# A change to a kernel

A Trainium2 kernel in Tile for eight cores. Each change is traced through the code before it is run; then its result is given, and at the end why.

## The inputs

From the reference program:

~~~python
D_MODEL = 1024
BATCH = 1
SEQ = 256
DEPTH = 4
N_MIXERS = 3
N_A = (DEPTH + 2) // 3
N_B = (DEPTH + 1) // 3
N_C = DEPTH // 3
CONV_WIDTH = 3
RET_HEADS = 4
RET_DK = D_MODEL // RET_HEADS
RET_DV = 2 * RET_DK
RET_VDIM = RET_HEADS * RET_DV
RET_CHUNK = 128
ROPE_BASE = 10000.0
SGU_HALF = 3 * D_MODEL
SGU_GROUPS = 4
SGU_GD = SGU_HALF // SGU_GROUPS
SGU_CHUNK = 128
N_EXPERTS = 16
N_GROUPS = 4
EXPERTS_PER_GROUP = N_EXPERTS // N_GROUPS
TOP_K = 2
D_EXPERT = D_MODEL // 2
PLE_DIM = 256
ALPHA = (2 * DEPTH) ** 0.25
BETA = (8 * DEPTH) ** -0.25
LN_EPS = 1e-5
kernel_name = "hybrid_conv_retention_sgu_moe_deepnorm"
_drawn_inputs = setup_float32
def setup_float32(seed: int = 0) -> dict:
    key = jax.random.key(0)
    ks = jax.random.split(key, 24)
    def nrm(k, shape, scale):
        return jax.random.normal(k, shape, jnp.float32) * scale
    return {
        "x": nrm(ks[0], (BATCH, SEQ, D_MODEL), 1.0),
        "p": nrm(ks[1], (DEPTH, BATCH, SEQ, PLE_DIM), 1.0),
        "a_w_in": nrm(ks[2], (N_A, D_MODEL, 3 * D_MODEL), D_MODEL ** -0.5),
        "a_conv_w": nrm(ks[3], (N_A, CONV_WIDTH, D_MODEL), CONV_WIDTH ** -0.5),
        "a_w_out": nrm(ks[4], (N_A, D_MODEL, D_MODEL), D_MODEL ** -0.5 * BETA),
        "b_w_in": nrm(ks[5], (N_B, D_MODEL, 2 * D_MODEL + 2 * RET_VDIM), D_MODEL ** -0.5),
        "b_w_out": nrm(ks[6], (N_B, RET_VDIM, D_MODEL), RET_VDIM ** -0.5 * BETA),
        "c_w_in": nrm(ks[7], (N_C, D_MODEL, 2 * SGU_HALF), D_MODEL ** -0.5),
        "c_ln_g": 1.0 + nrm(ks[8], (N_C, SGU_HALF), 0.02),
        "c_ln_b": nrm(ks[9], (N_C, SGU_HALF), 0.02),
        "c_w_s": nrm(ks[10], (N_C, SGU_GROUPS, SGU_CHUNK, SGU_CHUNK), 0.5 * SGU_CHUNK ** -0.5),
        "c_b_s": 1.0 + nrm(ks[11], (N_C, SGU_GROUPS, SGU_CHUNK), 0.1),
        "c_w_out": nrm(ks[12], (N_C, SGU_HALF, D_MODEL), SGU_HALF ** -0.5 * BETA),
        "router_w": nrm(ks[13], (D_MODEL, N_EXPERTS), D_MODEL ** -0.5),
        "router_b": nrm(ks[14], (N_EXPERTS,), 0.01),
        "moe_w_gate": nrm(ks[15], (DEPTH, N_EXPERTS, D_MODEL, D_EXPERT), D_MODEL ** -0.5),
        "moe_w_up": nrm(ks[16], (DEPTH, N_EXPERTS, D_MODEL, D_EXPERT), D_MODEL ** -0.5),
        "moe_w_down": nrm(ks[17], (DEPTH, N_EXPERTS, D_EXPERT, D_MODEL), D_EXPERT ** -0.5 * BETA),
        "ln_g": 1.0 + nrm(ks[18], (DEPTH, 2, D_MODEL), 0.02),
        "ln_b": nrm(ks[19], (DEPTH, 2, D_MODEL), 0.02),
        "ple_w_proj": nrm(ks[20], (DEPTH, PLE_DIM, D_MODEL), PLE_DIM ** -0.5),
        "ple_w_gate": nrm(ks[21], (DEPTH, D_MODEL, D_MODEL), D_MODEL ** -0.5),
        "ple_b_gate": nrm(ks[22], (DEPTH, D_MODEL), 0.02),
    }
def setup_float32(seed=0):
    import zlib
    import numpy as np
    out = dict(_drawn_inputs(seed))
    spreads = {}
    factors = {'c_ln_g': 26.394, 'c_ln_b': 22.346, 'ple_b_gate': 3.499}
    for name, (base, spread) in spreads.items():
        noise = np.random.default_rng([zlib.crc32(name.encode()), seed]).standard_normal(out[name].shape)
        drawn = base * np.exp(spread * noise) if base else spread * noise
        out[name] = __import__('jax').numpy.asarray(drawn.astype(out[name].dtype))
    for name, factor in factors.items():
        out[name] = (out[name] * factor).astype(out[name].dtype)
    return out
def setup_inputs():
    return {k: jnp.asarray(v).astype(jnp.bfloat16) for k, v in setup_float32(0).items()}
~~~

## The kernel

This version passes the check below. Parts that the changes do not touch are left out, as marked.

~~~python
import numpy as np
import ml_dtypes
import concourse.bass as bass
from concourse import mybir
BF = mybir.dt.bfloat16
F32 = mybir.dt.float32
HF = mybir.dt.float16
AF = mybir.ActivationFunctionType
ALU = mybir.AluOpType
DEPTH_DMA = 3
NSLOT = 14
PE, DV, AC, AT, X = "PE", "DVE", "ACT", "AT", "X"
XCH = 1.9
G8 = [list(range(8))]
DEPTH = 4
ALPHA = (2 * DEPTH) ** 0.25
EPS = 1e-5
ALL = ("core_a", "core_b", "hbm")
def input_shard_spec():
    return {
        "a_conv_w": (None, None, ALL),
        "a_w_out": (None, ALL, None),
# ... lines 23 to 38 left out
    sel = np.zeros((128, 16), np.float32)
# ... lines 40 to 62 left out
def kernel(tc, ins, outs):
    nc = tc.nc
    out = outs[0]
    V, S, T = nc.vector, nc.scalar, nc.tensor
# ... lines 67 to 71 left out
    vpid = nc.vector.partition_id()
    tpid = nc.tensor.partition_id()
    apid = nc.scalar.partition_id()
    from contextlib import ExitStack
    with ExitStack() as st:
        st.enter_context(nc.allow_low_precision(reason="row sums are kept in fp32 while summed, and rounded once"))
        cst = st.enter_context(tc.sbuf_pool(name="cst", bufs=1))
        wp = st.enter_context(tc.sbuf_pool(name="wp", bufs=NSLOT))
        act = st.enter_context(tc.sbuf_pool(name="act", bufs=1))
        psum = st.enter_context(tc.psum_pool(name="ps", bufs=4))
        cur = [0]
        def ps(shape, dt=F32, name="ps"):
            return psum.tile(shape, dt, tag=f"ps{cur[0]}", name=name)
        loads = []
        def load(dst, src, cost=0.79):
            d = nc.sync.dma_start(out=dst, in_=src)
            flight = 0.0
            for before, c_ in reversed(loads):
                flight += c_
                if flight > (3.0 if len(loads) < 40 else 2.2):
                    tc.add_manual_dep(d.ins, before.ins.name,
                                      mybir.DependencyInfo(mybir.DependencyClass.Sync, mybir.DependencyReason.DATA),
                                      reason="bound the loads in flight")
                    break
            loads.append((d, cost))
        sent = [None]
        def now_():
            return NOW
        NOW = [0]
        def exchange(dst, src, c, kind, **pat):
            with tc.collective(replica_groups=G8, shared_outs=[dst], sems=1, stream=f"{kind}{c}") as cc:
                n = cc.remote_dma_broadcast_einops(dst, src, remote_sem=cc.sems[0], **pat)
                print('XCH', src.tensor.name if hasattr(src,'tensor') else '', c, round(clock[0],2), list(nc.cur_bb.bb.instructions)[-1].name)
                cc.wait_inc(cc.sems[0], n, acquire=[dst])
                if sent[0] is not None:
                    tc.add_manual_dep(cc.last_trigger.ins, sent[0].ins.name,
                                      mybir.DependencyInfo(mybir.DependencyClass.NoSync, mybir.DependencyReason.DATA),
                                      reason="sends in the order written")
                sent[0] = cc.last_trigger
        xr = cst.tile([128, 2, 1024], BF, name="xr")
        x_in = ins["x"][0].rearrange("(c p) d -> p c d", p=128)
        nc.scalar.dma_start(out=xr[:, 0], in_=x_in[:, 0])
        misc = cst.tile([128, 400], BF, name="misc")
        nc.scalar.dma_start(out=misc[:], in_=misc_d[:, :])
        ident, sel, trilm, ones = misc[:, 0:128], misc[:, 128:144], misc[:, 144:272], misc[:, 272:400]
        bgr = cst.tile([10, 128], BF, name="bgr")
        nc.scalar.dma_start(out=bgr[0:4, :], in_=ins["ple_b_gate"][:, :])
        nc.scalar.dma_start(out=bgr[4:10, :], in_=ins["a_conv_w"].rearrange("l w c -> (l w) c"))
        epsr = cst.tile([1, 144], F32, name="epsr")
        nc.gpsimd.memset(epsr[:, 0:128], 1.0)
        nc.gpsimd.memset(epsr[:, 128:144], EPS)
        warm = cst.tile([128, 512], BF, name="warm")
        V.memset(warm[:], 1.0)
        identh = cst.tile([128, 128], HF, name="identh")
        aident = cst.tile([128, 128], F32, name="aident")
        amean = cst.tile([128, 128], F32, name="amean")
        selm = cst.tile([128, 8, 16], HF, name="selm")
        bgT = cst.tile([128, 10], F32, name="bgT")
        diag = cst.tile([128, 2, 3, 128], BF, name="diag")
        def warm_up(n):
            yield PE, 0.22 * n
            p_ = ps([128, 512])
            for _ in range(n):
                T.matmul(p_[:], lhsT=warm[:, 0:128], rhs=warm[:], start=True, stop=True)
        def own_residual(c):
            yield DV, 0.2
            xres[c] = act.tile([128, 8, 16], F32, tag=f"xres{c}", name=f"xres{c}")
            V.tensor_copy(out=xres[c][:], in_=xT[c][:, :, bass.ds(vpid * 16, 16)])
        xT = [None, None]
        xres = [None, None]
        def transpose_x(c):
# ... lines 143 to 147 left out
            xT[c] = act.tile([128, 8, 128], HF, tag=f"xT{c}", bufs=2, name=f"xT{c}")
            def other_half():
                yield AC, 0.5
                S.copy(out=xT[c][:, 4:8], in_=pt[:, 4:8])
# ... lines 152 to 154 left out
            yield o
            res_of[c] = spawn(own_residual(c))
        def conv_consts():
            yield AT, 12.6
            yield PE, 0.1
            pt = ps([128, 10], BF)
            T.transpose(pt[:], bgr[:], ident[0:10, 0:10])
            for sl in range(2):
# ... lines 163 to 170 left out
        def sum_consts():
            yield AT, 16.5
            yield DV, 0.5
            V.tensor_scalar(out=aident[:], in0=ident, scalar1=ALPHA, scalar2=None, op0=ALU.mult)
            V.tensor_scalar(out=amean[:], in0=ones, scalar1=-ALPHA, scalar2=None, op0=ALU.mult)
            V.tensor_scalar(out=selm[:], in0=sel.unsqueeze(1).to_broadcast([128, 8, 16]), scalar1=-1.0 / 1024, scalar2=None, op0=ALU.mult)
            yield AT, 22.0
            yield DV, 0.1
            V.tensor_copy(out=identh[:], in_=ident)
        zA = {}
        kqT = [None, None]
        vR = [None, None]
        def evict_half(rows, po, scale):
            if scale:
                yield scale[1]
            yield AC, 0.5
            S.activation(out=rows[:, 0:512], in_=po[:], func=AF.Copy, scale=scale[0][0][:, 0:1] if scale else 1.0, accum_out=rows[:, 1024:1025])
        def out_proj(z, wo, nk, c, nm, scale=None):
            po = [ps([128, 512]) for _ in range(2)]
            rows[c] = act.tile([128, 1026], HF, tag=f"rows{c}", name=nm)
            a = None
            for hh in range(2):
                yield PE, 0.265 * nk
                for b in range(nk):
                    T.matmul(po[hh][:], lhsT=z[:, b, :], rhs=wo[:, b, hh * 512:(hh + 1) * 512], start=(b == 0), stop=(b == nk - 1))
                if hh == 0:
                    a = spawn(evict_half(rows[c], po[0], scale))
            if scale:
                yield scale[1]
            yield DV, 0.72
            V.tensor_scalar(out=rows[c][:, 512:1024], in0=po[1][:], scalar1=scale[0][0][:, 0:1] if scale else 1.0, scalar2=0.0,
                            op0=ALU.mult, op1=ALU.add, accum_out=rows[c][:, 1025:1026])
            yield a
        def rs_sum(res, c):
            yield X, 0.1
            rv = act.tile([128, 1026], HF, tag=f"rv{c}", name="rv")
            exchange(rv[:], rows[c][:], c, "rs", rearrange="R (S i) f -> S (R i) f")
            yield X, XCH - 1.4
            yield DV, 0.25
            rsum = act.tile([128, 16], F32, tag=f"rsum{c}", name="rsum")
            V.tensor_reduce(out=rsum[:], in_=res()[:].rearrange("p m i -> p i m"), axis=mybir.AxisListType.X, op=ALU.add)
            yield PE, 0.5
            py = ps([128, 8, 16])
            T.matmul(py[:].rearrange("p m i -> p (m i)"), lhsT=aident[:], rhs=res()[:].rearrange("p m i -> p (m i)"), start=True, stop=False)
            T.matmul(py[:], lhsT=amean[:], rhs=rsum[:].unsqueeze(1).to_broadcast([128, 8, 16]), start=False, stop=False)
            yield X, 0.25
            yield PE, 0.31
            for q in range(2):
                T.matmul(py[:], lhsT=rv[:, 1024 + q:1025 + q].to_broadcast([128, 128]), rhs=selm[:], start=False, stop=False)
            for m in range(8):
                T.matmul(py[:, m, :], lhsT=rv[:, m * 128:(m + 1) * 128], rhs=sel, start=False, stop=(m == 7))
            return py
        I32 = mybir.dt.int32
        MAGIC = 0x5F3759DF
        def guess(y, e, halved):
            V.tensor_scalar(out=y[:].bitcast(I32), in0=e.bitcast(I32), scalar1=-0.5, scalar2=float(MAGIC - (0x800000 if halved else 0)),
                            op0=ALU.mult, op1=ALU.add)
        def rsqrt_rows(e, tag):
            y = act.tile([128, 1], F32, tag=f"rq{tag}", name="rq")
            t = act.tile([128, 1], F32, tag=f"ra{tag}", name="rqa")
            yield DV, 1.05
            guess(y, e, False)
            for step in (-3.0, -12.0):
                V.scalar_tensor_tensor(out=t[:], in0=y[:], scalar=e, in1=y[:], op0=ALU.mult, op1=ALU.mult)
                V.scalar_tensor_tensor(out=y[:], in0=t[:], scalar=step, in1=y[:], op0=ALU.add, op1=ALU.mult)
            return y
        def square(y2, py):
            yield AC, 0.2
            S.activation(out=y2[:], in_=py[:], func=AF.Square)
        def add_beta(h, y, bb):
            yield DV, 0.2
            V.tensor_tensor(out=h[:], in0=y[:], in1=bb, op=ALU.add)
        def layer_norm(py, l, w, c):
            o = l * 16 + w * 8
            gb = K["lnT"][:, o:o + 8].unsqueeze(2).to_broadcast([128, 8, 16])
            bb = K["lnT"][:, 64 + o:64 + o + 8].unsqueeze(2).to_broadcast([128, 8, 16])
            y2 = act.tile([128, 8, 16], BF, tag=f"y2{c}", name="y2")
            y = act.tile([128, 8, 16], F32, tag=f"y{c}", name="y")
            a = spawn(square(y2, py))
            yield PE, 0.05
            var = ps([128, 16])
# ... lines 252 to 258 left out
            n = lambda q: act.tile([128, 16], F32, tag=f"l{q}{c}", name=f"l{q}")
# ... lines 260 to 270 left out
            h16 = act.tile([128, 8, 16], HF, tag=f"h16{c}", name="h16")
            V.tensor_tensor(out=h16[:], in0=y[:], in1=bb, op=ALU.add)
            h = act.tile([128, 8, 16], F32, tag=f"h{c}{w}", name="h")
            return h, h16, spawn(add_beta(h, y, bb))
        def gather_T(h16, c):
            t = act.tile([128, 8, 8, 16], HF, tag=f"hT{c}", name=f"hT{c}")
            exchange(t[:].rearrange("p r k i -> p r (k i)"), h16[:].rearrange("p k i -> p (k i)"), c, "h", repeat="R p f -> S p R f")
            return t
        def mixer_a(l, c):
# ... lines 280 to 285 left out
            def gate(g):
                for k in range(8):
                    T.matmul(pg[:, g, :], lhsT=win[:, k, g, :], rhs=xT[c][:, k, :], start=(k == 0), stop=(k == 7))
            def late_gate():
                if first:
                    yield AT, 16.6
                yield PE, 0.53
                gate(0)
            if first:
# ... lines 295 to 300 left out
                gate(2)
                spawn(warm_up(4))
            else:
                gate(1)
                gate(2)
            lg = spawn(late_gate())
            if c == 0:
                zA[l] = act.tile([128, 258], HF, tag="zA", name="zA")
                nc.gpsimd.memset(zA[l][:, 0:2], 0.0)
            z, b0, sl = zA[l], c * 128, l // 3
            cc_ = act.tile([128, 128], F32, tag=f"cgate{c}", name="cgate")
            yield AC, 0.2
            S.copy(out=cc_[:], in_=pg[:, 1, :])
            yield DV, 0.33
            V.tensor_tensor(out=z[:, b0 + 2:b0 + 130], in0=pg[:, 2, :], in1=cc_[:], op=ALU.mult)
            mark(l)
            gate0 = act.tile([128, 128], F32, tag=f"ct{c}", name="ct")
            def gate_copy():
                yield lg
                yield AC, 0.2
                S.copy(out=gate0[:], in_=pg[:, 0, :])
            gc = spawn(gate_copy())
            yield PE, 0.2
            pc = ps([128, 128])
            for w in range(3):
                T.matmul(pc[:], lhsT=diag[:, sl, w, :], rhs=z[:, b0 + w:b0 + w + 128], start=(w == 0), stop=(w == 2))
            yield gc
            yield DV, 0.33
            zg = act.tile([128, 1, 128], HF, tag=f"zg{c}", name="zg")
            V.tensor_tensor(out=zg[:, 0, :], in0=pc[:], in1=gate0[:], op=ALU.mult)
            yield from out_proj(zg, wo[:].unsqueeze(1), 1, c, "rowsA")
        B = {}
        def b_consts():
            B["rope"] = cst.tile([128, 2, 2, 192], F32, name="rope")
            nc.sync.dma_start(out=B["rope"][:], in_=rope_d[bass.ds(spid % 2, 1)].rearrange("o p c a n -> (o p) c a n"))
            B["dec"] = cst.tile([128, 2, 64], F32, name="dec")
            nc.sync.dma_start(out=B["dec"][:], in_=dec_d[bass.ds(spid, 1)].rearrange("o p a n -> (o p) a n"))
            B["j"] = vpid % 2
            for c in range(2):
                B["zT", c] = cst.tile([128, 4, 128], HF, name=f"zTb{c}")
                nc.gpsimd.memset(B["zT", c][:], 0.0)
                B["sq", c] = cst.tile([128, 4, 128], BF, name=f"sqb{c}")
                nc.gpsimd.memset(B["sq", c][:], 0.0)
        def mixer_b(l, c):
            yield from need(("qk", l))
            yield PE, 1.6
            wqk, wv, wg, wo = W["qk", l], W["v", l], W["g", l], W["wo", l]
            xk, j = xT[c], B["j"]
            xq = [xk[:, k, bass.ds((tpid % 2) * 64, 64)] for k in range(8)]
            pk = ps([128, 2, 192])
            for b in range(2):
                for k in range(8):
# ... lines 353 to 355 left out
            sg = act.tile([128, 4, 64], F32, tag=f"fa{c}", name="sg")
            def values():
                yield from need(("v", l))
                yield PE, 2.1
                pv = ps([128, 512])
                for k in range(8):
                    T.matmul(pv[:], lhsT=xk[:, k, :], rhs=wv[:, k, :], start=(k == 0), stop=(k == 7))
                vR[c] = act.tile([128, 512], HF, tag=f"vR{c}", name="vR")
                vm = act.tile([128, 2], F32, tag=f"vm{c}", name="vm")
# ... lines 365 to 370 left out
            def gates():
                yield from need(("g", l))
                yield PE, 1.05
                pg = ps([128, 4, 64])
                for b in range(4):
                    for k in range(8):
                        T.matmul(pg[:, b, :], lhsT=wg[:, k, b * 128:(b + 1) * 128], rhs=xq[k], start=(k == 0), stop=(k == 7))
                yield AC, 0.4
                S.activation(out=sg[:], in_=pg[:], func=AF.Silu)
# ... lines 380 to 382 left out
            ra = act.tile([128, 2, 192], F32, tag="ra", name="ra")
            rb_ = act.tile([128, 2, 192], F32, tag="rbb", name="rbb")
# ... lines 385 to 387 left out
            kq = act.tile([128, 2, 192], HF, tag=f"kq{c}", name="kq")
# ... lines 389 to 399 left out
            sm = act.tile([128, 2, 64], HF, tag=f"sm{c}", name="sm")
# ... lines 401 to 403 left out
            yield PE, 0.27 * (c + 1)
            po_ = ps([128, 4, 64])
            for b in range(4):
                for s in range(c + 1):
                    T.matmul(po_[:, b, :], lhsT=vR[s][:, b * 128:(b + 1) * 128], rhs=sm[:, s, :], start=(s == 0), stop=(s == c))
            rq = [None]
            def spread():
                yield AC, 0.4
                sq = B["sq", c]
                S.activation(out=sq[:, :, bass.ds((apid % 2) * 64, 64)], in_=po_[:], func=AF.Square)
                yield PE, 0.1
                pvar = ps([128, 1])
                for b in range(4):
                    T.matmul(pvar[:], lhsT=sq[:, b, :], rhs=ones[:, 0:1], start=(b == 0), stop=(b == 3))
                e = act.tile([128, 1], F32, tag=f"be{c}", name="be")
                yield DV, 0.2
                V.tensor_scalar(out=e[:], in0=pvar[:], scalar1=512.0, scalar2=256 * EPS, op0=ALU.mult, op1=ALU.add)
                rq[0] = yield from rsqrt_rows(e[:, 0:1], f"b{c}")
            yield sgs
            yield DV, 0.4
            zT = B["zT", c]
            V.tensor_tensor(out=zT[:, :, bass.ds(j * 64, 64)], in0=po_[:], in1=sg[:], op=ALU.mult)
            sp = spawn(spread())
            yield from need(("wo", l))
            yield from out_proj(zT, wo, 4, c, "rowsB", (rq, sp))
        C = {}
        def c_consts():
            ws = cst.tile([128, 128], BF, name="ws")
            nc.sync.dma_start(out=ws[:], in_=ins["c_w_s"][0, 0])
            C["bs"] = cst.tile([1, 128], BF, name="cbs")
            nc.sync.dma_start(out=C["bs"][:], in_=ins["c_b_s"][0])
            for nm in ("c_ln_g", "c_ln_b"):
                C[nm] = cst.tile([128, 384], BF, name=nm + "_t")
                nc.sync.dma_start(out=C[nm][:], in_=ins[nm][0].partition_broadcast(128))
            C["one"] = cst.tile([1, 128], BF, name="one")
            nc.gpsimd.memset(C["one"][:], 1.0)
            yield AT, 70.0
            yield PE, 0.1
            pt = ps([128, 128], BF)
            T.transpose(pt[:], ws[:], ident)
            yield DV, 0.3
            C["ws"] = cst.tile([128, 128], BF, name="wsT")
            V.tensor_tensor(out=C["ws"][:], in0=pt[:], in1=trilm, op=ALU.mult)
        def mixer_c(l, c):
            yield from need(("v", l))
            yield PE, 1.6
            wv, wu, wo = W["v", l], W["u", l], W["wo", l]
            xk = xT[c]
            mark(l)
            pv = ps([128, 384])
            for k in range(8):
                T.matmul(pv[:], lhsT=xk[:, k, :], rhs=wv[:, k, :], start=(k == 0), stop=(k == 7))
            u = act.tile([128, 3, 128], F32, tag=f"fb{c}", name="cu32")
            def first_half():
                yield from need(("u", l))
                yield PE, 1.6
                pu = ps([128, 3, 128])
                for b in range(3):
                    for k in range(8):
                        T.matmul(pu[:, b, :], lhsT=wu[:, k, b * 128:(b + 1) * 128], rhs=xk[:, k, :], start=(k == 0), stop=(k == 7))
                yield AC, 0.5
                S.activation(out=u[:], in_=pu[:], func=AF.Gelu)
            yield AC, 1.7
            v = act.tile([128, 384], HF, tag=f"fa{c}", name="cv16")
# ... lines 468 to 470 left out
            bs = act.tile([128, 6], F32, tag=f"cbs{c}", name="cbst")
            V.bn_stats(out=bs[:], in_=v[:])
            mv = act.tile([128, 2], F32, tag=f"cmv{c}", name="cmv")
# ... lines 474 to 476 left out
            sa = act.tile([128, 8, 2], F32, tag=f"csa{c}", name="csa")
            exchange(sa[:], mv[:], c, "s", repeat="R p f -> S p R f")
            vg = act.tile([128, 384], HF, tag=f"cvn{c}", name="cvg")
            def by_gain():
                yield DV, 0.5
                V.tensor_tensor(out=vg[:], in0=v[:], in1=C["c_ln_g"][:], op=ALU.mult)
            sg = spawn(by_gain())
            yield X, XCH - 0.6
            yield DV, 0.6
            s2 = act.tile([128, 4], F32, tag=f"cs2{c}", name="cs2")
# ... lines 487 to 489 left out
            V.tensor_scalar(out=s2[:, 3:4], in0=s2[:, 3:4], scalar1=0.0, scalar2=8 * EPS, op0=ALU.max, op1=ALU.add)
            rq = yield from rsqrt_rows(s2[:, 3:4], f"s{c}")
            yield DV, 0.5
            wr = act.tile([128, 2, 128], HF, tag=f"wr{c}", name="wr")
            V.tensor_scalar(out=wr[:, 0, :], in0=C["ws"][:], scalar1=rq[:, 0:1], scalar2=8 ** 0.5 / 16, op0=ALU.mult, op1=ALU.mult)
            V.tensor_scalar(out=wr[:, 1, :], in0=wr[:, 0, :], scalar1=s2[:, 0:1], scalar2=-0.125, op0=ALU.mult, op1=ALU.mult)
            yield su
            yield sg
            yield PE, 0.8
            pvs = ps([128, 3, 128])
            for b in range(3):
                cols = slice(b * 128, (b + 1) * 128)
                T.matmul(pvs[:, b, :], lhsT=C["c_ln_b"][:, cols], rhs=C["ws"][:], start=True, stop=False)
                T.matmul(pvs[:, b, :], lhsT=C["one"][:], rhs=C["bs"][:], start=False, stop=False)
                T.matmul(pvs[:, b, :], lhsT=vg[:, cols], rhs=wr[:, 0, :], start=False, stop=False)
                T.matmul(pvs[:, b, :], lhsT=C["c_ln_g"][:, cols], rhs=wr[:, 1, :], start=False, stop=True)
            yield DV, 0.6
            zT = act.tile([128, 3, 128], HF, tag=f"mhe{c}", bufs=2, name="czT")
            V.tensor_tensor(out=zT[:], in0=pvs[:], in1=u[:], op=ALU.mult)
            yield from need(("wo", l))
            yield from out_proj(zT, wo, 3, c, "rowsC")
        def router(h, l, c):
            yield PE, 0.27
            pl = ps([16, 16])
            for m in range(8):
                T.matmul(pl[:], lhsT=h[:, m, :], rhs=K["rw32"][:, m, :], start=(m == 0), stop=(m == 7))
            a = lambda n, w=16: act.tile([16, w], F32, tag=f"r{n}{c}", name=f"r{n}")
            sc, sl_, t8, wt, gs = a("sc"), a("sl"), a("t8", 8), a("wt"), a("gs", 4)
            yield AC, 0.1
            S.activation(out=sc[:], in_=pl[:], func=AF.Tanh, scale=0.5)
            yield DV, 0.4
            V.tensor_scalar(out=sc[:], in0=sc[:], scalar1=0.5, scalar2=0.5, op0=ALU.mult, op1=ALU.add)
            V.tensor_tensor(out=sl_[:], in0=sc[:], in1=K["rb32"][:], op=ALU.add)
            yield DV, 1.0
            hl = act.tile([16, 2, 4, 2], F32, tag=f"rhl{c}", name="rhl")
            sv = sl_[:].rearrange("p (g x) -> p g x", g=4)
            V.tensor_tensor(out=hl[:, 0], in0=sv[:, :, 0:2], in1=sv[:, :, 2:4], op=ALU.max)
            V.tensor_tensor(out=hl[:, 1], in0=sv[:, :, 0:2], in1=sv[:, :, 2:4], op=ALU.min)
            q4 = act.tile([16, 4, 4], F32, tag=f"rq4{c}", name="rq4")
            V.tensor_tensor(out=q4[:, 0], in0=hl[:, 0, :, 0], in1=hl[:, 0, :, 1], op=ALU.max)
            V.tensor_tensor(out=q4[:, 1], in0=hl[:, 0, :, 0], in1=hl[:, 0, :, 1], op=ALU.min)
            V.tensor_tensor(out=q4[:, 2], in0=hl[:, 1, :, 0], in1=hl[:, 1, :, 1], op=ALU.max)
            V.tensor_tensor(out=q4[:, 1], in0=q4[:, 1], in1=q4[:, 2], op=ALU.max)
            V.tensor_tensor(out=gs[:], in0=q4[:, 0], in1=q4[:, 1], op=ALU.add)
            gm = a("gm", 1)
            V.tensor_reduce(out=gm[:], in_=gs[:], axis=mybir.AxisListType.X, op=ALU.max)
            yield DV, 1.4
            V.tensor_scalar(out=gs[:], in0=gs[:], scalar1=gm[:], scalar2=-1e30, op0=ALU.is_lt, op1=ALU.mult)
            V.tensor_tensor(out=sl_[:].rearrange("p (g x) -> p g x", g=4), in0=sv, in1=gs[:].unsqueeze(2).to_broadcast([16, 4, 4]), op=ALU.add)
            V.max(out=t8[:], in_=sl_[:])
            V.scalar_tensor_tensor(out=wt[:], in0=sl_[:], scalar=t8[:, 1:2], in1=sc[:], op0=ALU.is_ge, op1=ALU.mult)
            V.tensor_reduce(out=gm[:], in_=wt[:], axis=mybir.AxisListType.X, op=ALU.add)
            w2 = a("w2")
            V.reciprocal(out=gm[:], in_=gm[:])
            V.tensor_scalar(out=w2[:], in0=wt[:], scalar1=gm[:], scalar2=0.5 if by_tanh(l, c) else 1.0, op0=ALU.mult, op1=ALU.mult)
            yield X, 0.1
            wms[c] = act.tile([128, 2], F32, tag=f"wm{c}", name="wm")
            exchange(wms[c][:], w2[:], c, "w", rearrange="R p (S e) -> S (R p) e")
            yield X, XCH - 0.7
        def by_tanh(l, c):
            return l == 2 or (l == 1 and c == 1)
        def ffn_gate(sg, p_, tanh):
            yield AC, 0.62
            if not tanh:
                S.activation(out=sg[:], in_=p_[:], func=AF.Silu)
                return
            S.activation(out=sg[:], in_=p_[:], func=AF.Tanh, scale=0.5)
            yield DV, 0.65
            V.scalar_tensor_tensor(out=sg[:], in0=sg[:], scalar=1.0, in1=p_[:], op0=ALU.add, op1=ALU.mult)
        def ffn_mul(he, sg, p_, after):
            yield after
            yield DV, 0.65
            V.tensor_tensor(out=he[:], in0=p_[:], in1=sg[:], op=ALU.mult)
        def ffn_scale(tmp, po, wm, routed):
            yield routed
            yield AC, 0.6
            S.activation(out=tmp, in_=po[:], func=AF.Copy, scale=wms[wm][:, 0:1])
        def ffn_add(row, total, po, tmp, wm, after):
            yield after
            yield DV, 0.75
            V.scalar_tensor_tensor(out=row, in0=po[:], scalar=wms[wm][:, 1:2], in1=tmp, op0=ALU.mult, op1=ALU.add, accum_out=total)
        def moe(l, c, routed):
            hT, hes, muls = hTs[c], [], []
            for e in range(2):
                pp = []
                for i in range(2):
                    yield from need(("moe", l, 3 * e + i))
                    for b in range(4):
                        yield PE, 0.53
                        if b == 0:
                            pp.append(ps([128, 4, 128]))
                        for k in range(8):
                            T.matmul(pp[i][:, b, :], lhsT=W["moe", l, 3 * e + i][:, k, b * 128:(b + 1) * 128], rhs=hT[:, :, k, :], start=(k == 0), stop=(k == 7))
                    if c == 1:
                        fin_stage(("moe", l, 3 * e + i))
                    if i == 0:
                        sg = act.tile([128, 4, 128], HF, tag=f"msg{c}", name="msg")
                        ga = spawn(ffn_gate(sg, pp[0], by_tanh(l, c)))
                he = act.tile([128, 4, 128], HF, tag=f"mhe{c}", bufs=2, name="mhe")
                hes.append(he)
                muls.append(spawn(ffn_mul(he, sg, pp[1], ga)))
            tmp = act.tile([128, 1024], HF, tag=f"mtmp{c}", name="mtmp")
            rows[c] = act.tile([128, 1026], HF, tag=f"rows{c}", name="rowsM")
            scaled = [None, None]
            for e in range(2):
                yield muls[e]
                yield from need(("moe", l, 3 * e + 2))
                for hh in range(2):
                    yield PE, 1.05
                    po = ps([128, 512])
                    cols = slice(hh * 512, (hh + 1) * 512)
                    for b in range(4):
                        T.matmul(po[:], lhsT=hes[e][:, b, :], rhs=W["moe", l, 3 * e + 2][:, b, cols], start=(b == 0), stop=(b == 3))
                    if e == 0:
                        scaled[hh] = spawn(ffn_scale(tmp[:, cols], po, c, routed))
                    else:
                        last = spawn(ffn_add(rows[c][:, cols], rows[c][:, 1024 + hh:1025 + hh], po, tmp[:, cols], c, scaled[hh]))
                if c == 1:
                    fin_stage(("moe", l, 3 * e + 2))
            yield last
        embs = {}
        def embed(l):
            yield X, 9.0
            yield from need(("pr", l))
            yield PE, 0.3
            pr = W["pr", l]
            pt = ps([128, 2, 2, 128], BF)
            for k in range(2):
                for c in range(2):
                    T.transpose(pt[:, k, c, :], pr[:, c, k * 128:(k + 1) * 128], ident)
            pT = act.tile([128, 2, 256], BF, tag="pT", name="pT")
            yield AC, 0.5
            S.copy(out=pT[:], in_=pt[:].rearrange("p k c t -> p k (c t)"))
            yield PE, 0.3
            pe_ = ps([128, 256])
            for k in range(2):
                T.matmul(pe_[:], lhsT=K["wpj"][:, l, k, :], rhs=pT[:, k, :], start=(k == 0), stop=(k == 1))
            embs[l] = act.tile([128, 256], F32, tag="emb", bufs=2, name="emb")
            yield AC, 0.3
            S.activation(out=embs[l][:], in_=pe_[:], func=AF.Copy, scale=0.5)
        def residual(ga, h, c):
            yield X, XCH - 0.7
            yield h[1]
            yield DV, 0.2
            xres[c] = act.tile([128, 8, 16], F32, tag=f"xres{c}", name="xres")
            V.tensor_tensor(out=xres[c][:], in0=ga[:], in1=h[0][:], op=ALU.add)
        def ple(hT, h, l, c):
            yield from need(("plg", l))
            yield PE, 0.53
            pg = ps([128, 128])
# ... lines 640 to 643 left out
            g = act.tile([128, 128], F32, tag=f"pg{c}", name="pg")
# ... lines 645 to 649 left out
            x16 = act.tile([128, 8, 16], HF, tag=f"x16{c}", name="x16")
# ... lines 651 to 653 left out
        K = {}
        lnr = cst.tile([128, 128], BF, name="lnr")
        nc.gpsimd.dma_start(out=lnr[0:64, :], in_=ins["ln_g"].rearrange("l w (m p) -> (l w m) p", p=128))
        nc.gpsimd.dma_start(out=lnr[64:128, :], in_=ins["ln_b"].rearrange("l w (m p) -> (l w m) p", p=128))
        wpj = cst.tile([128, DEPTH, 2, 128], BF, name="wpj")
        K["wpj"] = wpj
        rw = cst.tile([128, 8, 16], BF, name="rw")
        nc.gpsimd.dma_start(out=rw[:], in_=ins["router_w"].rearrange("(k p) e -> p k e", p=128))
        rb = cst.tile([16, 16], BF, name="rb")
        nc.gpsimd.dma_start(out=rb[:], in_=ins["router_b"][:].partition_broadcast(16))
        def late_consts():
# ... lines 665 to 669 left out
            lnT = cst.tile([128, 128], F32, name="lnT")
            V.tensor_scalar(out=lnT[:, 0:64], in0=pt[:, 0:64], scalar1=2.0, scalar2=None, op0=ALU.mult)
            V.tensor_copy(out=lnT[:, 64:128], in_=pt[:, 64:128])
            rw32 = cst.tile([128, 8, 16], F32, name="rw32")
            V.tensor_copy(out=rw32[:], in_=rw[:])
            rb32 = cst.tile([16, 16], F32, name="rb32")
# ... lines 676 to 678 left out
        def add(key, stage, shape, pieces):
            items.append((key, stage, shape, pieces))
        def kp(ap):
            return ap.rearrange("(k p) n -> p k n", p=128)
        def whole(src, n):
            q = 4 if n % 4 == 0 else n
            return [(lambda t, a=a: t[:, a:a + n // q], src[:, a:a + n // q]) for a in range(0, n, n // q)]
        hd = spid // 2
        for l in range(DEPTH):
# ... lines 688 to 692 left out
            elif l == 1:
# ... lines 694 to 697 left out
                add(("g", l), ("mix", l), [128, 8, 512], whole(wi[:, :, bass.ds(hd * 512 + 4096, 512)], 8))
                add(("wo", l), ("mix", l), [128, 4, 1024], whole(kp(ins["b_w_out"][0]), 4))
            else:
                wi = kp(ins["c_w_in"][0])
                add(("v", l), ("mix", l), [128, 8, 384], whole(wi[:, :, bass.ds(spid * 384 + 3072, 384)], 8))
                add(("u", l), ("mix", l), [128, 8, 384], whole(wi[:, :, bass.ds(spid * 384, 384)], 8))
                add(("wo", l), ("mix", l), [128, 3, 1024], whole(kp(ins["c_w_out"][0]), 3))
            for e in range(2):
                if e == 1:
                    add(("pr", l), None, [128, 2, 256], [(lambda t: t[:], ins["p"][l, 0].rearrange("(c t) f -> t c f", c=2))])
                for i, nm in enumerate(("moe_w_gate", "moe_w_up")):
                    add(("moe", l, 3 * e + i), ("moe", l, 3 * e + i), [128, 8, 512], whole(kp(ins[nm][l, e]), 8))
            for e in range(2):
                add(("moe", l, 3 * e + 2), ("moe", l, 3 * e + 2), [128, 4, 1024], whole(kp(ins["moe_w_down"][l, e]), 4))
            add(("plg", l), None, [128, 8, 128], [(lambda t, k=k: t[:, k:k + 4], kp(ins["ple_w_gate"][l])[:, k:k + 4]) for k in (0, 4)])
        W, done, nxt, ring = {}, set(), [0], []
        arrive, at = {}, 11.0
        for key, stage, shape, pieces in items:
            n = 1
            for d in shape[1:]:
                n *= d
            at += n * 256 / 330e3 * (2 if key[0] in ("win", "plg") else 1)
            if key == ("wo", 0):
                at += 0.8
            arrive[key] = at + 1.8 if at < 60 else 0
        rows, hTs, wms, emb_of = [None] * 2, [None] * 2, [None] * 2, {}
        MIX = {0: mixer_a, 1: mixer_b, 2: mixer_c}
        def feed():
            while nxt[0] < len(items):
                key, stage, shape, pieces = items[nxt[0]]
                if stage is None:
                    if key[1] >= 2 and ("ple", key[1] - 2) not in done:
                        return
                    t = act.tile(shape, BF, tag=key[0], bufs=2, name=key[0])
                else:
                    if len(ring) >= NSLOT and ring[-NSLOT] not in done:
                        return
                    ring.append(stage)
                    t = wp.tile(shape, BF, tag="w", name="w")
                for f, src in pieces:
                    load(f(t), src)
                if key == ("wo", 0):
                    load(xr[:, 1], x_in[:, 1])
                if key == ("moe", 0, 3):
                    for a in (0, 2):
                        load(wpj[:, a:a + 2], ins["ple_w_proj"].rearrange("l (k p) n -> p l k n", p=128)[:, a:a + 2])
                W[key] = t
                nxt[0] += 1
        def need(key):
            while key not in W:
                yield X, 0.3
            yield AT, arrive[key]
        def mark(l):
            mixed[l].end, mixed[l].over = clock[0], True
        def fin_stage(*keys):
            done.update(keys)
            feed()
        z_of = {}
        def program(c):
            for l in range(DEPTH):
# ... lines 758 to 771 left out
                def route(h=h, hd_=hd_):
                    yield hd_
                    yield from router(h, l, c)
# ... lines 775 to 787 left out
                if l < 3:
                    xT[c] = act.tile([128, 8, 128], HF, tag=f"xT{c}", bufs=2, name=f"xT{c}")
                    exchange(xT[c][:], x16, c, "x", repeat="R p f -> S p R f")
                    ga = act.tile([128, 8, 16], F32, tag=f"ga{c}", name="ga")
# ... lines 792 to 800 left out
                xo = act.tile([128, 128], BF, tag=f"xo{c}", name="xo")
                V.tensor_copy(out=xo[:], in_=pt[:])
                yield X, 0.1
                fin = act.tile([128, 8, 128], BF, tag=f"mtmp{c}", name="fin")
# ... lines 805 to 807 left out
            def __init__(self, gen, prio, c, ready):
                self.gen, self.prio, self.c, self.ready = gen, prio, c, ready
                self.over, self.end, self.want, self.on, self.last, self.age = False, 0.0, None, None, None, 0
        tasks, free, clock, LAT = [], {PE: 0.0, DV: 0.0, AC: 0.0}, [12.0], 0.13
        now_prio, res_of, loads_seen = [0], [None, None], []
        def spawn(gen, prio=0):
            t = Task(gen, prio or now_prio[0], cur[0], clock[0])
            t.age = len(loads_seen)
            loads_seen.append(0)
            tasks.append(t)
            advance(t)
            return t
# ... lines 820 to 889 left out
~~~

## The check

Each version is built for the chip and then run in the instruction-level simulator with its race detector on. The run must end, and the outputs must be finite and agree with the reference within bounds. A version can fail by a data race, a semaphore race, a deadlock, NaN or inf, wrong values, a read of memory that it has not written, or a refusal by the build. The simulator fills memory that was never written with NaN and refuses most reads of bytes that still belong to an earlier tile. Tile gives a tile its slot at its first write; tiles of one tag take their slots in the order in which the code first writes them, while other ready work may be reordered; a deadlock over slots is found when the kernel is built.

## Change 1, to the kernel above

~~~diff
--- before.py
+++ after.py
@@ -95,13 +95,9 @@
                     break
             loads.append((d, cost))
         sent = [None]
-        def now_():
-            return NOW
-        NOW = [0]
         def exchange(dst, src, c, kind, **pat):
             with tc.collective(replica_groups=G8, shared_outs=[dst], sems=1, stream=f"{kind}{c}") as cc:
                 n = cc.remote_dma_broadcast_einops(dst, src, remote_sem=cc.sems[0], **pat)
-                print('XCH', src.tensor.name if hasattr(src,'tensor') else '', c, round(clock[0],2), list(nc.cur_bb.bb.instructions)[-1].name)
                 cc.wait_inc(cc.sems[0], n, acquire=[dst])
                 if sent[0] is not None:
                     tc.add_manual_dep(cc.last_trigger.ins, sent[0].ins.name,
@@ -180,45 +176,66 @@
         zA = {}
         kqT = [None, None]
         vR = [None, None]
-        def evict_half(rows, po, scale):
+        def new_rows(c):
+            rows[c] = [act.tile([128, 514], HF, tag=f"rows{c}{q}", name=f"rows{q}") for q in range(2)]
+            rvs[c] = [None, None]
+        def send_half(c, q):
+            rvs[c][q] = act.tile([128, 514], HF, tag=f"rv{c}{q}", name=f"rv{q}")
+            exchange(rvs[c][q][:], rows[c][q][:], c, f"r{q}", rearrange="R (S i) f -> S (R i) f")
+        def evict_half(c, po, scale):
             if scale:
                 yield scale[1]
-            yield AC, 0.5
-            S.activation(out=rows[:, 0:512], in_=po[:], func=AF.Copy, scale=scale[0][0][:, 0:1] if scale else 1.0, accum_out=rows[:, 1024:1025])
-        def out_proj(z, wo, nk, c, nm, scale=None):
-            po = [ps([128, 512]) for _ in range(2)]
-            rows[c] = act.tile([128, 1026], HF, tag=f"rows{c}", name=nm)
-            a = None
-            for hh in range(2):
-                yield PE, 0.265 * nk
-                for b in range(nk):
-                    T.matmul(po[hh][:], lhsT=z[:, b, :], rhs=wo[:, b, hh * 512:(hh + 1) * 512], start=(b == 0), stop=(b == nk - 1))
-                if hh == 0:
-                    a = spawn(evict_half(rows[c], po[0], scale))
+            yield AC, 0.6
+            S.activation(out=rows[c][0][:, 0:512], in_=po[:], func=AF.Copy, scale=scale[0][0][:, 0:1] if scale else 1.0, accum_out=rows[c][0][:, 512:513])
+            yield X, 0.1
+            send_half(c, 0)
+        def evict_last(c, po, scale):
             if scale:
                 yield scale[1]
-            yield DV, 0.72
-            V.tensor_scalar(out=rows[c][:, 512:1024], in0=po[1][:], scalar1=scale[0][0][:, 0:1] if scale else 1.0, scalar2=0.0,
-                            op0=ALU.mult, op1=ALU.add, accum_out=rows[c][:, 1025:1026])
+            yield AC, 0.35
+            S.activation(out=rows[c][1][:, 256:512], in_=po[:, 256:512], func=AF.Copy, scale=scale[0][0][:, 0:1] if scale else 1.0, accum_out=rows[c][1][:, 513:514])
+        def out_proj(z, wo, nk, c, scale=None):
+            po = [ps([128, 512]) for _ in range(2)]
+            new_rows(c)
+            yield PE, 0.265 * nk
+            for b in range(nk):
+                T.matmul(po[0][:], lhsT=z[:, b, :], rhs=wo[:, b, 0:512], start=(b == 0), stop=(b == nk - 1))
+            a = spawn(evict_half(c, po[0], scale))
+            for q in range(2):
+                yield PE, 0.135 * nk
+                for b in range(nk):
+                    T.matmul(po[1][:, q * 256:(q + 1) * 256], lhsT=z[:, b, :], rhs=wo[:, b, 512 + q * 256:768 + q * 256], start=(b == 0), stop=(b == nk - 1))
+                if q == 0:
+                    e = spawn(evict_mid(c, po[1], scale))
+            yield spawn(evict_last(c, po[1], scale))
+            yield e
             yield a
+        def evict_mid(c, po, scale):
+            if scale:
+                yield scale[1]
+            yield DV, 0.4
+            V.tensor_scalar(out=rows[c][1][:, 0:256], in0=po[:, 0:256], scalar1=scale[0][0][:, 0:1] if scale else 1.0, scalar2=0.0,
+                            op0=ALU.mult, op1=ALU.add, accum_out=rows[c][1][:, 512:513])
         def rs_sum(res, c):
             yield X, 0.1
-            rv = act.tile([128, 1026], HF, tag=f"rv{c}", name="rv")
-            exchange(rv[:], rows[c][:], c, "rs", rearrange="R (S i) f -> S (R i) f")
-            yield X, XCH - 1.4
+            send_half(c, 1)
+            yield X, XCH - 1.6
             yield DV, 0.25
             rsum = act.tile([128, 16], F32, tag=f"rsum{c}", name="rsum")
             V.tensor_reduce(out=rsum[:], in_=res()[:].rearrange("p m i -> p i m"), axis=mybir.AxisListType.X, op=ALU.add)
-            yield PE, 0.5
+            yield PE, 0.6
             py = ps([128, 8, 16])
             T.matmul(py[:].rearrange("p m i -> p (m i)"), lhsT=aident[:], rhs=res()[:].rearrange("p m i -> p (m i)"), start=True, stop=False)
             T.matmul(py[:], lhsT=amean[:], rhs=rsum[:].unsqueeze(1).to_broadcast([128, 8, 16]), start=False, stop=False)
-            yield X, 0.25
-            yield PE, 0.31
-            for q in range(2):
-                T.matmul(py[:], lhsT=rv[:, 1024 + q:1025 + q].to_broadcast([128, 128]), rhs=selm[:], start=False, stop=False)
-            for m in range(8):
-                T.matmul(py[:, m, :], lhsT=rv[:, m * 128:(m + 1) * 128], rhs=sel, start=False, stop=(m == 7))
+            for half in range(2):
+                rv = rvs[c][half]
+                for q in range(1 + half):
+                    T.matmul(py[:], lhsT=rv[:, 512 + q:513 + q].to_broadcast([128, 128]), rhs=selm[:], start=False, stop=False)
+                for m in range(4):
+                    T.matmul(py[:, 4 * half + m, :], lhsT=rv[:, m * 128:(m + 1) * 128], rhs=sel, start=False, stop=(m == 3 and half == 1))
+                if half == 0:
+                    yield X, 0.2
+                    yield PE, 0.25
             return py
         I32 = mybir.dt.int32
         MAGIC = 0x5F3759DF
@@ -328,7 +345,7 @@
             yield DV, 0.33
             zg = act.tile([128, 1, 128], HF, tag=f"zg{c}", name="zg")
             V.tensor_tensor(out=zg[:, 0, :], in0=pc[:], in1=gate0[:], op=ALU.mult)
-            yield from out_proj(zg, wo[:].unsqueeze(1), 1, c, "rowsA")
+            yield from out_proj(zg, wo[:].unsqueeze(1), 1, c)
         B = {}
         def b_consts():
             B["rope"] = cst.tile([128, 2, 2, 192], F32, name="rope")
@@ -425,7 +442,7 @@
             V.tensor_tensor(out=zT[:, :, bass.ds(j * 64, 64)], in0=po_[:], in1=sg[:], op=ALU.mult)
             sp = spawn(spread())
             yield from need(("wo", l))
-            yield from out_proj(zT, wo, 4, c, "rowsB", (rq, sp))
+            yield from out_proj(zT, wo, 4, c, (rq, sp))
         C = {}
         def c_consts():
             ws = cst.tile([128, 128], BF, name="ws")
@@ -507,7 +524,7 @@
             zT = act.tile([128, 3, 128], HF, tag=f"mhe{c}", bufs=2, name="czT")
             V.tensor_tensor(out=zT[:], in0=pvs[:], in1=u[:], op=ALU.mult)
             yield from need(("wo", l))
-            yield from out_proj(zT, wo, 3, c, "rowsC")
+            yield from out_proj(zT, wo, 3, c)
         def router(h, l, c):
             yield PE, 0.27
             pl = ps([16, 16])
@@ -564,10 +581,17 @@
             yield routed
             yield AC, 0.6
             S.activation(out=tmp, in_=po[:], func=AF.Copy, scale=wms[wm][:, 0:1])
-        def ffn_add(row, total, po, tmp, wm, after):
+        def ffn_add(c, part, po, tmp, after):
             yield after
-            yield DV, 0.75
-            V.scalar_tensor_tensor(out=row, in0=po[:], scalar=wms[wm][:, 1:2], in1=tmp, op0=ALU.mult, op1=ALU.add, accum_out=total)
+            yield DV, 0.42 if part else 0.75
+            r = rows[c][min(part, 1)]
+            o, n = (0, 512) if part == 0 else (256 * (part - 1), 256)
+            tot = 512 + (part == 2)
+            V.scalar_tensor_tensor(out=r[:, o:o + n], in0=po[:, o:o + n], scalar=wms[c][:, 1:2], in1=tmp[:, o:o + n], op0=ALU.mult, op1=ALU.add,
+                                   accum_out=r[:, tot:tot + 1])
+            if part == 0:
+                yield X, 0.1
+                send_half(c, 0)
         def moe(l, c, routed):
             hT, hes, muls = hTs[c], [], []
             for e in range(2):
@@ -589,24 +613,27 @@
                 hes.append(he)
                 muls.append(spawn(ffn_mul(he, sg, pp[1], ga)))
             tmp = act.tile([128, 1024], HF, tag=f"mtmp{c}", name="mtmp")
-            rows[c] = act.tile([128, 1026], HF, tag=f"rows{c}", name="rowsM")
-            scaled = [None, None]
+            new_rows(c)
+            scaled, adds = [None, None], []
             for e in range(2):
                 yield muls[e]
                 yield from need(("moe", l, 3 * e + 2))
+                w = W["moe", l, 3 * e + 2]
                 for hh in range(2):
-                    yield PE, 1.05
                     po = ps([128, 512])
-                    cols = slice(hh * 512, (hh + 1) * 512)
-                    for b in range(4):
-                        T.matmul(po[:], lhsT=hes[e][:, b, :], rhs=W["moe", l, 3 * e + 2][:, b, cols], start=(b == 0), stop=(b == 3))
-                    if e == 0:
-                        scaled[hh] = spawn(ffn_scale(tmp[:, cols], po, c, routed))
-                    else:
-                        last = spawn(ffn_add(rows[c][:, cols], rows[c][:, 1024 + hh:1025 + hh], po, tmp[:, cols], c, scaled[hh]))
+                    half = tmp[:, hh * 512:(hh + 1) * 512]
+                    for o, n in ((0, 512),) if e * hh == 0 else ((0, 256), (256, 256)):
+                        yield PE, 1.05 * n / 512
+                        for b in range(4):
+                            T.matmul(po[:, o:o + n], lhsT=hes[e][:, b, :], rhs=w[:, b, hh * 512 + o:hh * 512 + o + n], start=(b == 0), stop=(b == 3))
+                        if e == 0:
+                            scaled[hh] = spawn(ffn_scale(half, po, c, routed))
+                        else:
+                            adds.append(spawn(ffn_add(c, hh + (o > 0), po, half, scaled[hh])))
                 if c == 1:
                     fin_stage(("moe", l, 3 * e + 2))
-            yield last
+            for a in adds:
+                yield a
         embs = {}
         def embed(l):
             yield X, 9.0
@@ -720,7 +747,7 @@
             if key == ("wo", 0):
                 at += 0.8
             arrive[key] = at + 1.8 if at < 60 else 0
-        rows, hTs, wms, emb_of = [None] * 2, [None] * 2, [None] * 2, {}
+        rows, rvs, hTs, wms, emb_of = [None] * 2, [None] * 2, [None] * 2, [None] * 2, {}
         MIX = {0: mixer_a, 1: mixer_b, 2: mixer_c}
         def feed():
             while nxt[0] < len(items):
~~~

### Trace

1. Hunks in the diff's order.
- `exchange`: a `print` and the unused `now_`/`NOW` go.
- `out_proj`, `evict_half`, `evict_mid`, `evict_last`: rows become two HF tiles [128, 514] per c, tags `rows{c}0` and `rows{c}1`. The second output bank is filled in two 256-column groups. `send_half` adds tiles `rv{c}{q}` and streams `r0{c}`, `r1{c}`.
- `rs_sum`: sends half 1 only, then sums two `rv` tiles into `py`.
- Mixers A, B, C: the name argument goes.
- `ffn_add` and `moe`: parts 0, 1, 2 replace two halves, and part 0 sends half 0.
- `rvs` is added beside `rows`.

2. Do all callers match the signatures? Mixer A passes `(zg, ..., 1, c)`, mixer C passes `(zT, wo, 3, c)`, and mixer B adds `(rq, sp)`, which lands in `scale`. `scale[0][0]` is `rq[0]`, and `yield scale[1]` waits for `spread`, which sets it. `evict_mid` is defined after `out_proj` but in the enclosing scope, before any generator runs. `rvs` is bound in the same function before `program` is run. `print` had no effect on instructions. Names close.

3. Which columns do the mixer matmuls cover? With q=0, `po[1][:, 0:256]` takes `wo` columns 512:768. With q=1, `po[1][:, 256:512]` takes 768:1024. `po[0]` takes 0:512. All 1024 columns are covered once.

4. Does the second group's `start=True` damage the first? Both lie in one 2 KiB bank. The Trainium skill's PSUM page says the first-matmul flag clears written-bits over the bank, not data. The q=0 group has issued its last matmul (b = nk-1) before q=1 begins, and nothing accumulates onto it afterwards. Its data stays readable.

5. Can engines collide in that bank? VectorE reads `po[:, 0:256]` in `evict_mid` while TensorE may want 256:512, and ScalarE reads 256:512 in `evict_last`. These are different columns of one bank, which would collide on the chip if unordered. Both are accesses of a single PSUM tile, and Tile serialises same-bank accesses of two engines within a tensor. The same holds for `ffn_add` parts 1 and 2 against the e=1, hh=1 matmuls. Ordered, at a cost in time.

6. MoE loop by hand. For e=0, hh=0 and hh=1, `e * hh == 0`, so there is one (0,512) group each, and `scaled[0]`, `scaled[1]` are set once each. For e=1, hh=0: one (0,512) group, part `0 + False` = 0. For e=1, hh=1: (0,256) gives part 1, and (256,256) gives part 2. The weight slice `hh * 512 + o` gives 512:768 and 768:1024. In `ffn_add`, part 0 uses `rows[c][0]`, o=0, n=512, tot=512; part 1 uses `rows[c][1]`, o=0, n=256, tot=512; part 2 uses `rows[c][1]`, o=256, n=256, tot=513. `tmp` is the 512-wide `half`, so the slices stay inside it. The values agree with the earlier formula.

7. Is the weight tile released early? `fin_stage` for 3e+2 is called after both hh loops have issued their matmuls, as before. The tile reuse is dependency-tracked.

8. Is half 0 complete when sent? `evict_half` writes `rows[c][0][:, 0:512]` and `accum_out=rows[c][0][:, 512:513]`, then calls `send_half(c, 0)`, so data and total precede the send in trace order. `out_proj` yields `a`, `e` and the last eviction before returning, so `rs_sum` finds `rvs[c][0]` set. In `moe` every entry of `adds` is awaited, with the part 0 task ending after its send. Half 1 is complete before `send_half(c, 1)`.

9. Does the summation use the right columns? Half 0, q=0: `rv[:, 512:513]`, the total over 512 columns. Half 1, q=0 and q=1: columns 512 and 513, the two 256-column totals. Together that is the full row sum. `m` runs 0..3 in each half: `py[:, 4 * half + m]` hits 0..3, then 4..7, with `rv[:, m*128:(m+1)*128]` inside 0:512. Only the first matmul has `start=True`; the final one has `stop=True`. The arithmetic closes.

10. What exactly is sent? `exchange(rvs[c][q][:], rows[c][q][:], ...)` takes the full tile, columns 0:514, for both q. Who writes every one of those columns?
- `rows[c][1]`: `evict_mid` writes 0:256 and 512; `evict_last` writes 256:512 and 513. For MoE, parts 1 and 2 write the same set. All 514 are written.
- `rows[c][0]`: `evict_half` writes 0:512 and 512:513. For MoE, part 0 writes 0:512 and 512:513. Column 513 has no writer.

11. Could another line fill column 513 of the half-0 tile? `new_rows` only calls `act.tile`, with no memset. The tag `rows{c}0` is used for this tile alone in the printed lines, and each tile has the same gap, so an earlier tile under that tag did not write those two bytes either. The old [128, 1026] tile had both totals, 1024 and 1025, written by ScalarE and VectorE; splitting gave half 0 room for two totals but only one writer. So the broadcast reads bytes 1026..1027 of each of the 128 partitions with nothing stored there.

12. Is it harmless because nobody consumes it? `rs_sum` with half=0 takes `range(1)`, so only column 512 is read by TensorE, and `rv[:, 513]` of half 0 does not enter `py`. The outputs would therefore stay finite. The send itself, however, is a read of never-written memory, which the check counts as a failure by itself. It occurs on the first mixer's first half-0 send, on every schedule.

13. Remaining places. Space: rows go from 2052 to 2 × 1028 bytes per partition per c, and rv likewise, so growth is small apart from padding. Slots: each `rv{c}{q}` has one buffer, and its previous readers are matmuls issued in an earlier `rs_sum`. Sends follow one order on all cores through `sent[0]`. The scheduler body `advance` is left out and not guessed at. Operands: ScalarE and VectorE read PSUM and write HF to SBUF, which is legal, with one PSUM tensor input each.

14. Weighing. Values, bank sharing and send order close. The one open fault is column 513 of `rows[c][0]`, sent unwritten and certain on every schedule. The forecast is that the simulator objects at the first half-0 exchange to a read of memory never written. The doubt left is whether a transfer of an unconsumed NaN is let through, in which case the version would pass.

Verdict before the run: it reads memory that it has not written, or goes out of bounds (chance of passing: 22 in 100).

### Result

The version read memory that it had not written, or went out of bounds.

~~~text
concourse.bass_interp.WorkerFailure: Worker process crashed during simulation: 8 (exit code 1)
Worker 8 raised RuntimeError: Attempt to read data for sbuf tensor rows0_325 (id: 55) accessed memory that's partially uninitialized
~~~

## Trying a fix

Steps 10 to 12 found this: `rows0_325` is a tile named `rows0`, the half-0 tile, partially uninitialized at column 513. A repair can store a finite value there before the send. In `new_rows`, one memset serves mixers and MoE and keeps the 514-column transfer.

~~~diff
--- before.py
+++ after.py
@@ -179,4 +179,5 @@
         def new_rows(c):
             rows[c] = [act.tile([128, 514], HF, tag=f"rows{c}{q}", name=f"rows{q}") for q in range(2)]
+            V.memset(rows[c][0][:, 513:514], 0.0)
             rvs[c] = [None, None]
         def send_half(c, q):
~~~

Column 513 now has a writer in every half-0 tile, traced before `send_half(c, 0)`, so the whole source is stored. The memset becomes the tile's first write and waits for the previous half-0 send under that tag, which is traced earlier, so no slot cycle is visible. No space is added. What remains is a fault that the early read hid, such as an ordering fault between the two halves' streams; the printed lines show none. Chance of passing: 82 in 100.

The patched version passed the check.

The patched version passed: with column 513 stored, the whole half-0 tile can be sent, and no other fault showed. The patched version was not run on a chip. The patch removes the unwritten read that the check refuses and keeps both half sends. No core computes with the zero that it stores, so it changes no output and only quiets the check. It adds one small VectorE write per `new_rows`, which has to wait for the previous half-0 send from that tag, and the unused column still travels. Narrowing the half-0 tiles is another place to mend.

## Why change 1 failed

The deciding rule comes from the stated check and the message: every byte sent by a `rearrange=` broadcast like this one must have been written, whether or not a receiver uses it. Before the change, the single [128, 1026] tile had a writer for both of its total columns, so the whole-tile send was complete.

On a chip the stray column would carry leftover bytes that nothing consumes, because `rs_sum` runs `range(1 + half)` and reads only column 512 of half 0. By the code only the checker objects; not run on a chip.

The trace in hindsight. The forecast was right and the cause is the real one; steps 10 to 12 decided it. Step 11's bytes recount correctly: column 513 at 2 bytes is 1026..1027. The result settles step 14's doubt: a sent value that nothing consumes is still refused.

To carry over. When a buffer is split, count the columns written in each part against the columns that its send reads, even where the receiver never uses them.
